# A change to a kernel

A Trainium2 kernel in Tile. Each change is traced through the code before it is run; then its result is given, and at the end why.

## The inputs

From the reference program:

~~~python
D_MODEL = 1024
BATCH = 1
SEQ = 256
DEPTH = 2
HEAD_DIM = 64
N_NSA_HEADS = 8
N_NSA_KV = 2
NSA_GROUP = N_NSA_HEADS // N_NSA_KV
N_FOX_HEADS = 8
MIX_WIDTH = (N_NSA_HEADS + N_FOX_HEADS) * HEAD_DIM
N_BRANCH = 3
CMP_LEN = 32
CMP_STRIDE = 16
CMP_HIDDEN = 256
SEL_BLOCK = 64
SEL_TOPK = 16
WINDOW = 512
Q_BLOCK = 128
SEL_Q_BLOCK = 32
ROPE_THETA = 500000.0
ROPE_DIMS = HEAD_DIM // 4
D_FF = 4 * D_MODEL
NORM_EPS = 1e-6
NEG_INF = -1e30
FORCED_SCORE = 1e4
NSA_Q_COLS = N_NSA_HEADS * HEAD_DIM
KV_COLS = N_NSA_KV * HEAD_DIM
NSA_GATE_COLS = N_NSA_HEADS * N_BRANCH
FOX_COLS = N_FOX_HEADS * HEAD_DIM
FOX_F_COLS = N_FOX_HEADS
COL_SIZES = (NSA_Q_COLS, KV_COLS, KV_COLS, KV_COLS, KV_COLS, KV_COLS, KV_COLS, NSA_GATE_COLS, FOX_COLS, FOX_COLS, FOX_COLS, FOX_F_COLS)
IN_COLS = NSA_Q_COLS + 6 * KV_COLS + NSA_GATE_COLS + 3 * FOX_COLS + FOX_F_COLS
kernel_name = "nsa_fox_hymba_sandwich_trunk"
_drawn_inputs = setup_inputs
def setup_inputs(seed: int = 0) -> dict:
    key = jax.random.key(seed)
    ks = jax.random.split(key, 22)
    f32 = jnp.float32
    nrm = lambda k, shape, fan_in: jax.random.normal(k, shape, f32) * (fan_in ** -0.5)
    small = lambda k, shape, sc: sc * jax.random.normal(k, shape, f32)
    gain = lambda k: 1.0 + 0.05 * jax.random.normal(k, (DEPTH, D_MODEL), f32)
    cmp_in = CMP_LEN * HEAD_DIM
    return {
        "x": jax.random.normal(ks[0], (BATCH, SEQ, D_MODEL), f32),
        "w_in": nrm(ks[1], (DEPTH, D_MODEL, IN_COLS), D_MODEL),
        "b_nsa_gate": small(ks[2], (DEPTH, NSA_GATE_COLS), 0.01),
        "b_forget": jax.random.uniform(ks[3], (DEPTH, N_FOX_HEADS), f32, minval=1.0, maxval=6.0),
        "cmp_pos_k": small(ks[4], (DEPTH, CMP_LEN, HEAD_DIM), 0.1),
        "cmp_w1_k": nrm(ks[5], (DEPTH, cmp_in, CMP_HIDDEN), cmp_in),
        "cmp_b1_k": small(ks[6], (DEPTH, CMP_HIDDEN), 0.01),
        "cmp_w2_k": nrm(ks[7], (DEPTH, CMP_HIDDEN, HEAD_DIM), CMP_HIDDEN),
        "cmp_b2_k": small(ks[8], (DEPTH, HEAD_DIM), 0.01),
        "cmp_pos_v": small(ks[9], (DEPTH, CMP_LEN, HEAD_DIM), 0.1),
        "cmp_w1_v": nrm(ks[10], (DEPTH, cmp_in, CMP_HIDDEN), cmp_in),
        "cmp_b1_v": small(ks[11], (DEPTH, CMP_HIDDEN), 0.01),
        "cmp_w2_v": nrm(ks[12], (DEPTH, CMP_HIDDEN, HEAD_DIM), CMP_HIDDEN),
        "cmp_b2_v": small(ks[13], (DEPTH, HEAD_DIM), 0.01),
        "w_out": nrm(ks[14], (DEPTH, MIX_WIDTH, D_MODEL), MIX_WIDTH),
        "w_up": nrm(ks[15], (DEPTH, D_MODEL, D_FF), D_MODEL),
        "w_down": nrm(ks[16], (DEPTH, D_FF, D_MODEL), D_FF),
        "g_pre_mix": gain(ks[17]),
        "g_post_mix": gain(ks[18]),
        "g_pre_mlp": gain(ks[19]),
        "g_post_mlp": gain(ks[20]),
    }
def setup_inputs(seed=0):
    import zlib
    import numpy as np
    out = dict(_drawn_inputs(seed))
    spreads = {}
    factors = {'b_nsa_gate': 26.762,
     'cmp_pos_k': 6.475,
     'cmp_b1_k': 64.0,
     'cmp_b2_k': 64.0,
     'cmp_b1_v': 8.0,
     'cmp_b2_v': 5.165}
    for name, (base, spread) in spreads.items():
        noise = np.random.default_rng([zlib.crc32(name.encode()), seed]).standard_normal(out[name].shape)
        drawn = base * np.exp(spread * noise) if base else spread * noise
        out[name] = __import__('jax').numpy.asarray(drawn.astype(out[name].dtype))
    for name, factor in factors.items():
        out[name] = (out[name] * factor).astype(out[name].dtype)
    return out
~~~

## The kernel

This version passes the check below.

~~~python
from contextlib import ExitStack
import numpy as np
import concourse.bass as bass
import concourse.tile as tile
from concourse import mybir
F32 = mybir.dt.float32
F32R = mybir.dt.float32r
AF = mybir.ActivationFunctionType
OP = mybir.AluOpType
PSUM = bass.MemoryType.PSUM
P = 128
D = 1024
S = 256
NT = 2
DEPTH = 2
HD = 64
FF = 4096
NIN = 2848
NEG = -1e30
PRIO = 400
EPS = 1e-6
SEGS = ((0, 128, 0), (128, 384, 1))
GELU_C = 1.5957691216057308
C_ID, C_ROPE, C_SID, C_TRI, C_MASK, C_CM, C_M01, C_ROW, C_SEL, C_END = np.cumsum(
    [0, 128, 64, 32, 256, 256, 32, 32, 8, 8]).tolist()
def constants():
    c = np.zeros((P, C_END), np.float32)
    i = np.arange(P)
    c[:, C_ID:C_ID + P] = np.eye(P)
    causal = np.where(i[None, :] <= i[:, None], 0.0, NEG)
    c[:, C_MASK + 128:C_MASK + 256] = causal
    c[:, C_TRI:C_TRI + 128] = i[:, None] <= i[None, :]
    c[:, C_TRI + 128:C_TRI + 256] = 1.0
    inv = np.float32(500000.0) ** (-np.arange(8, dtype=np.float32) * np.float32(2.0) / np.float32(16.0))
    for t in range(NT):
        ang = (i + t * P).astype(np.float32)[:, None] * inv[None, :].astype(np.float32)
        o = C_ROPE + 32 * t
        c[:, o:o + 8] = c[:, o + 8:o + 16] = np.cos(ang)
        c[:, o + 16:o + 24] = -np.sin(ang)
        c[:, o + 24:o + 32] = np.sin(ang)
        ok = (16 * np.arange(16) + 31)[None, :] <= (i + t * P)[:, None]
        c[:, C_CM + 16 * t:C_CM + 16 * t + 16] = np.where(ok, 0.0, NEG)
        c[:, C_M01 + 16 * t:C_M01 + 16 * t + 16] = ok
    for h in range(8):
        c[16 * h:16 * h + 16, C_ROW + h] = 1.0
        c[h, C_SEL + h] = c[64 + h, C_SEL + h] = 1.0
    for m in range(32):
        c[m::32, C_SID + m] = 1.0
    return c
class Weights:
    LOADS, SPLITS = 7, 2
    def __init__(self, nc, pool, units):
        self.nc, self.pool, self.units = nc, pool, units
        self.raw, self.done = {}, {}
        self.loaded = self.cut = 0
    def load(self, upto):
        while self.loaded <= min(upto, len(self.units) - 1):
            i = self.loaded
            self.loaded += 1
            kind, shape, src = self.units[i]
            raw = self.pool.tile([P] + shape, F32, name="wraw", tag="raw", bufs=self.LOADS - self.SPLITS)
            self.nc.sync.dma_start(raw, src)
            self.raw[i] = raw
    def split(self, upto):
        while self.cut <= min(upto, len(self.units) - 1):
            i = self.cut
            self.cut += 1
            kind, shape, src = self.units[i]
            raw = self.raw.pop(i)
            if kind == "raw":
                self.done[i] = raw
                continue
            hi = self.pool.tile([P] + shape, F32R, name="whi", tag="whi", bufs=6)
            lo = self.pool.tile([P] + shape, F32R, name="wlo", tag="wlo", bufs=6)
            self.nc.scalar.activation(hi, raw, AF.Copy)
            self.nc.vector.tensor_sub(lo, raw, hi.bitcast(F32))
            self.done[i] = (hi, lo)
    def get(self, i):
        self.load(i + self.SPLITS)
        self.split(i + self.SPLITS)
        self.load(i + self.LOADS)
        return self.done.pop(i)
def body(tc, A, consts_in, out):
    with ExitStack() as ctx:
        sb = ctx.enter_context(tc.tile_pool(name="sb", bufs=1))
        wp = ctx.enter_context(tc.tile_pool(name="wp", bufs=1))
        pp = ctx.enter_context(tc.tile_pool(name="pp", bufs=1, space=PSUM))
        trunk(tc, A, consts_in, out, sb, wp, pp)
def trunk(tc, A, consts_in, out, sb, wp, pp):
    nc = tc.nc
    def psum(tag):
        return pp.tile([P, 512], F32, name=tag, tag=tag, bufs={"acc": 4, "s": 3, "o": 1}[tag])
    def small(shape, name, bufs=2):
        return sb.tile(shape, F32, name=name, tag=name, bufs=bufs)
    units, index = [], {}
    def add_unit(key, shape, src, kind="split"):
        index[key] = len(units)
        units.append((kind, shape, src))
    PARTS = [(0, 2), (2, 4), (4, 6), (6, 8)]
    FIRST = [(0, 1), (1, 2), (2, 4), (4, 6), (6, 8)]
    parts_of = lambda l, c: FIRST if (l, c) == (0, 0) else PARTS
    CHUNKS = [(512, 1024), (1024, 1312), (0, 512), (1312, 1824), (1824, 2336), (2336, 2848)]
    RIDES = {}
    seq = [(1, 2), (1, 3), (2, 0), (2, 1), (2, 2), (2, 3), (3, 0), (3, 1)]
    for j, cq in enumerate(seq):
        RIDES[cq] = ("kv"[j // 4], j % 4)
    for l in range(DEPTH):
        w_in = A["w_in"][l].rearrange("(k p) n -> p k n", p=P)
        for c, (a, b) in enumerate(CHUNKS):
            for q, (k0, k1) in enumerate(parts_of(l, c)):
                add_unit((l, "in", c, q), [k1 - k0, b - a], w_in[:, k0:k1, a:b])
                if (c, q) in RIDES:
                    s, j = RIDES[c, q]
                    w1 = A["cmp_w1_" + s][l].rearrange("(k p) n -> p k n", p=P)
                    add_unit((l, "w1" + s, j), [4, 256], w1[:, 4 * j:4 * j + 4, :], "raw")
        wo = A["w_out"][l].rearrange("(k p) n -> p k n", p=P)
        for k in range(8):
            add_unit((l, "out", k), [1, D], wo[:, k:k + 1, :])
        wu = A["w_up"][l].rearrange("(k p) n -> p k n", p=P)
        wd = A["w_down"][l].rearrange("(k p) n -> p k n", p=P)
        def up_units(fc):
            for q in range(4):
                add_unit((l, "up", fc, q), [2, 512],
                         wu[:, 2 * q:2 * q + 2, fc * 512:fc * 512 + 512])
        up_units(0)
        for fc in range(8):
            if fc < 7:
                up_units(fc + 1)
            for q in range(4):
                add_unit((l, "dn", fc, q), [1, D], wd[:, 4 * fc + q:4 * fc + q + 1, :])
    W = Weights(nc, wp, units)
    def weight(*key):
        return W.get(index[key])
    nc.scalar.preload_act_table_set("natural_log_exp_and_others")
    X = [sb.tile([P, D], F32, name=f"x{t}") for t in range(NT)]
    cst = sb.tile([P, C_END], F32, name="cst")
    ident = cst[:, C_ID:C_ID + P]
    xin = A["x"][0].rearrange("(t p) d -> t p d", p=P)
    grow = sb.tile([P, D], F32, name="grow", tag="gain", bufs=2)[0:1, :]
    nc.sync.dma_start(grow, A["g_pre_mix"][0:1, :])
    nc.sync.dma_start(cst[:, :P], consts_in[:, :P])
    for n in range(2):
        nc.sync.dma_start(X[0][:, n * 512:n * 512 + 512], xin[0][:, n * 512:n * 512 + 512])
    W.load(1)
    nc.sync.dma_start(X[1], xin[1])
    W.load(3)
    nc.sync.dma_start(cst[:, P:C_TRI], consts_in[:, P:C_TRI])
    W.load(4)
    eps_t = small([P, 1], "eps", 1)
    nc.vector.memset(eps_t, EPS)
    one_t = small([P, 1], "one", 1)
    nc.vector.memset(one_t, 1.0)
    ones_row = small([1, P], "ones_row", 1)
    nc.vector.memset(ones_row, 1.0)
    kst = {}
    kbd = sb.tile([P, 2, 2, 16], F32, name="kbd")
    nc.vector.memset(kbd, 0.0)
    for s in "kv":
        kst[s] = sb.tile([P, 16, 2, 16], F32, name="kst" + s)
        nc.vector.memset(kst[s][:, 8:, :, 15:16], 0.0)
    lf = [sb.tile([P, 72], F32, name=f"lf{t}") for t in range(NT)]
    for t in range(NT):
        nc.vector.memset(lf[t], 0.0)
    def load_gain(name, l):
        g = sb.tile([P, D], F32, name=name, tag="gain", bufs=2)
        nc.sync.dma_start(g, A[name][l].partition_broadcast(P))
        return g
    def load_params(l):
        rows = small([37, P], "rows", 1)
        nc.sync.dma_start(rows, A["rows"][l])
        bias = small([P, 96], "bias")
        nc.sync.dma_start(bias, A["bias"][l].partition_broadcast(P))
        w2t = small([P, 2, 2, 2, HD], "w2", 1)
        nc.sync.dma_start(w2t, A["w2"][l])
        return rows, bias, {"k": w2t[:, 0], "v": w2t[:, 1]}
    tokt = lambda name: sb.tile([P, 512], F32, name=name, tag="tok", bufs=4)
    def mm3(ps, a, b, start, stop, check=True):
        for j, (u, v) in enumerate(((0, 0), (0, 1), (1, 0))):
            nc.tensor.matmul(ps, a[u], b[v], start=start and j == 0, stop=stop and j == 2,
                             skip_group_check=not check)
    def split(src, dst):
        nc.scalar.activation(dst[0], src, AF.Copy)
        nc.vector.tensor_sub(dst[1], src, dst[0].bitcast(F32))
    def rsqrt_into(v, tag):
        y = small([P, 1], tag + "y", 4)
        nc.scalar.activation(y, v, AF.Ln, bias=eps_t)
        nc.scalar.activation(y, y, AF.Exp, scale=-0.5)
        t = small([P, 1], tag + "t", 4)
        nc.vector.tensor_scalar(t, v, EPS, -0.5, op0=OP.add, op1=OP.mult)
        nc.vector.scalar_tensor_tensor(t, y, t, y, op0=OP.mult, op1=OP.mult)
        r = small([P, 1], tag + "r", 4)
        nc.vector.scalar_tensor_tensor(r, t, 1.5, y, op0=OP.add, op1=OP.mult)
        return r
    def rstd_of_x(t, tag):
        junk = small([P, 512], "rl").bitcast(mybir.dt.bfloat16)
        ssq = small([P, 1], tag + "s")
        nc.scalar.activation(junk, X[t], AF.Square, scale=1.0 / 32.0, accum_out=ssq)
        return rsqrt_into(ssq, tag)
    def new_xT():
        return [sb.tile([P, 8, S], F32R, name=f"xT{j}", tag=f"xT{j}", bufs=1) for j in range(2)]
    half = lambda n: slice(n * 512, n * 512 + 512)
    def to_xT(t, n, xg, xT):
        ps = psum("s")
        for k in range(4):
            nc.tensor.transpose(ps[:, k * P:k * P + P], xg[:, k * P:k * P + P], ident)
        split(ps.rearrange("p (k n) -> p k n", k=4), [y[:, 4 * n:4 * n + 4, t * P:t * P + P] for y in xT])
    def pre_gain(g_post, g_next):
        xo = []
        for t in range(NT):
            xo.append(sb.tile([P, D], F32, name="xo", tag="xo", bufs=2))
            nc.vector.tensor_mul(xo[t], X[t], g_next)
        nc.vector.tensor_mul(g_next, g_next, g_post)
        return g_next, xo
    def sandwich(t, acc, g_post, pre=None, xT=None, r4=None, r2=None, store=None):
        sq = small([P, 2], "sq")
        m = small([P, D], "pm", 1)
        mg = small([P, D], "pmg", 1) if pre else None
        for n in range(2):
            junk = small([P, 512], "rl")
            nc.scalar.activation(junk, acc[n], AF.Square, scale=1.0 / 32.0, accum_out=sq[:, n:n + 1])
            if pre:
                nc.vector.tensor_mul(mg[:, half(n)], acc[n], pre[0][:, half(n)])
            else:
                nc.vector.tensor_mul(m[:, half(n)], acc[n], g_post[:, half(n)])
        v = small([P, 1], "ss")
        if r4 is None:
            nc.vector.tensor_add(v, sq[:, 0:1], sq[:, 1:2])
        else:
            nc.vector.tensor_scalar(v, sq[:, 0:1], sq[:, 1:2], r4, op0=OP.add, op1=OP.mult)
        r = rsqrt_into(v, "pn")
        if r2 is not None:
            rr = small([P, 1], "pnrr", 4)
            nc.vector.tensor_mul(rr, r, r2)
            r = rr
        if pre:
            xg = []
            for n in range(2):
                xg.append(tokt("xg"))
                for c in (0, 256):
                    a = n * 512 + c
                    nc.vector.scalar_tensor_tensor(xg[n][:, c:c + 256], mg[:, a:a + 256], r, pre[1][t][:, a:a + 256],
                                                   op0=OP.mult, op1=OP.add)
            yield
            for n in range(2):
                to_xT(t, n, xg[n], xT)
            yield
            for n in range(2):
                nc.vector.tensor_mul(m[:, half(n)], acc[n], g_post[:, half(n)])
        for n in range(2):
            nc.vector.scalar_tensor_tensor(X[t][:, half(n)], m[:, half(n)], r, X[t][:, half(n)],
                                           op0=OP.mult, op1=OP.add)
            if store is not None:
                nc.sync.dma_start(store[:, half(n)], X[t][:, half(n)])
        yield
    def rope(dst, src, t, nh):
        o = C_ROPE + 32 * t
        cc = cst[:, None, o:o + 16].to_broadcast([P, nh, 16])
        ns = cst[:, None, o + 16:o + 24].to_broadcast([P, nh, 8])
        sn = cst[:, None, o + 24:o + 32].to_broadcast([P, nh, 8])
        t1 = small([P, 8, 16], "rope1")[:, :nh, :]
        t2 = small([P, 8, 16], "rope2")[:, :nh, :]
        nc.vector.tensor_mul(t1[:, :, 0:8], src[:, :, 8:16], ns)
        nc.vector.tensor_mul(t1[:, :, 8:16], src[:, :, 0:8], sn)
        nc.vector.tensor_mul(t2, src[:, :, 0:16], cc)
        nc.vector.tensor_add(dst[:, :, 0:16], t2, t1)
    qT_tile = lambda name: sb.tile([P, 4, S], F32, name=name, tag="qT", bufs=3)
    heads = lambda x: x.rearrange("p (h d) -> p h d", d=HD)
    gps = [psum("acc") for n in range(2)]
    for n in range(2):
        nc.tensor.matmul(gps[n], ones_row, grow[:, half(n)], start=True, stop=True)
    xT = new_xT()
    for n in range(2):
        xg = tokt("xg")
        nc.vector.tensor_mul(xg, X[0][:, half(n)], gps[n])
        to_xT(0, n, xg, xT)
    selr = sb.tile([P, 8], F32R, name="selr")
    r_mix = [None, None]
    carry = None
    for l in range(DEPTH):
        first = l == 0
        if first:
            params = load_params(0)
            nc.sync.dma_start(cst[:, C_TRI:], consts_in[:, C_TRI:])
        rows, bias, w2 = params
        smT = small([P, 37], "smT", 1)
        posT = {"k": smT[:, 0:16], "v": smT[:, 16:32]}
        b1T = smT[:, 32:36]
        b2k = smT[:, 36:37]
        kv_tok, kS, kW, q_tok, q_rot = ([None] * 2 for _ in range(5))
        vS, vW, fV, gate = ([None] * 2 for _ in range(4))
        T = {}
        oT = {}
        accs = {}
        def dup(dst, src, r):
            nc.scalar.activation(dst.rearrange("p (h j d) -> p h j d", j=2, d=HD),
                                 heads(src)[:, :, None, :].to_broadcast([P, src.shape[1] // HD, 2, HD]),
                                 AF.Copy, scale=r)
        def evac0(t, ps):
            r = r_mix[t]
            kv_tok[t] = tokt("kv_tok")
            dup(kv_tok[t], ps[:, 0:256], r)
            kS[t] = small([P, 256], "kS")
            dup(kS[t], ps[:, 256:384], r)
            vS[t] = small([P, 128], "vS")
            nc.vector.tensor_scalar(vS[t], ps[:, 384:512], r, None, op0=OP.mult)
            rope(heads(kS[t]), heads(kS[t]), t, 4)
        def evac1(t, ps):
            r = r_mix[t]
            kW[t] = small([P, 256], "kW")
            dup(kW[t], ps[:, 0:128], r)
            z = small([P, 32], "z")
            nc.vector.scalar_tensor_tensor(z, ps[:, 256:288], r, bias[:, 0:32], op0=OP.mult, op1=OP.add)
            vW[t] = small([P, 128], "vW")
            nc.vector.tensor_scalar(vW[t], ps[:, 128:256], r, None, op0=OP.mult)
            zf = z[:, 24:32]
            a = small([P, 8], "absz")
            nc.vector.scalar_tensor_tensor(a, zf, -1.0, zf, op0=OP.mult, op1=OP.max)
            gate[t] = small([P, 24], "gate")
            nc.scalar.activation(gate[t], z[:, 0:24], AF.Exp, scale=-1.0)
            nc.scalar.activation(a, a, AF.Exp, scale=-1.0)
            nc.scalar.activation(a, a, AF.Ln, bias=one_t)
            m = small([P, 8], "minz")
            nc.vector.tensor_scalar(m, zf, 0.0, -8.0, op0=OP.min, op1=OP.mult)
            rope(heads(kW[t]), heads(kW[t]), t, 4)
            nc.vector.tensor_scalar(gate[t], gate[t], 1.0, None, op0=OP.add)
            nc.vector.reciprocal(gate[t], gate[t])
            for o in (0, 64):
                nc.vector.scalar_tensor_tensor(lf[t][:, o:o + 8], a, 8.0, m, op0=OP.mult, op1=OP.add)
        def evac2(t, ps):
            q_tok[t], q_rot[t] = tokt("q_tok"), tokt("q_rot")
            nc.scalar.activation(q_tok[t], ps, AF.Copy, scale=r_mix[t])
            nc.vector.tensor_scalar(q_rot[t], ps, r_mix[t], None, op0=OP.mult)
            rope(heads(q_rot[t]), heads(q_tok[t]), t, 8)
        def evac_tok(name):
            def f(t, ps):
                if name == "fV":
                    fV[t] = sb.tile([P, 512], F32, name="fV", tag="fV", bufs=2)
                    nc.scalar.activation(fV[t], ps, AF.Copy, scale=r_mix[t])
                else:
                    T[name, t] = tokt(name)
                    if t:
                        nc.scalar.activation(T[name, t], ps, AF.Copy, scale=r_mix[t])
                    else:
                        nc.vector.tensor_scalar(T[name, t], ps, r_mix[t], None, op0=OP.mult)
            return f
        def transpose_into(dst, src, t, eng):
            ps = psum("s")
            for j in range(4):
                nc.tensor.transpose(ps[:, j * P:j * P + P], src[:, j * P:j * P + P], ident)
            o = dst[:, :, t * P:t * P + P]
            i = ps.rearrange("p (j n) -> p j n", j=4)
            if eng:
                nc.scalar.activation(o, i, AF.Copy)
            else:
                nc.vector.tensor_copy(o, i)
        def k_transpose(src):
            ps = psum("s")
            for g in range(2):
                for t in range(NT):
                    nc.tensor.transpose(ps[:, g * S + t * P:g * S + t * P + P], src[t][:, g * P:g * P + P], ident)
            kT = small([P, 2, S], "kT")
            nc.scalar.activation(kT, ps.rearrange("p (g n) -> p g n", g=2), AF.Copy)
            return kT
        def gather_blocks(si):
            s = "kv"[si]
            ps = psum("s")
            for g in range(2):
                for t in range(NT):
                    nc.tensor.transpose(ps[:, g * S + t * P:g * S + t * P + P],
                                        kv_tok[t][:, (2 * si + g) * P:(2 * si + g) * P + P], ident)
            for g in range(2):
                src = ps[:, g * S:g * S + S].rearrange("p (c i j) -> p i c j", c=16, j=2)
                for j in range(2):
                    h = slice(j * HD, j * HD + HD)
                    nc.vector.tensor_add(kst[s][h, 0:8, g, :], src[h, :, :, j],
                                         posT[s][h, 0:8, None].to_broadcast([HD, 8, 16]))
                    nc.vector.tensor_add(kst[s][h, 8:16, g, 0:15], src[h, :, 1:16, j],
                                         posT[s][h, 8:16, None].to_broadcast([HD, 8, 15]))
        def hidden_part(s, q):
            if q == 0:
                T["hid"] = psum("o")
            w1 = weight(l, "w1" + s, q)
            for c in range(4):
                i = 4 * q + c
                nc.tensor.matmul(T["hid"][32 * c:32 * c + 32, :256],
                                 kst[s][:, i, :, :].rearrange("p g n -> p (g n)"), w1[:, c, :],
                                 start=q == 0, stop=q == 3, tile_position=(0, 32 * c))
            if q == 3:
                T["hs" + s] = small([P, 256], "hs")
                nc.vector.tensor_copy(T["hs" + s], T["hid"][:, :256])
        def hidden_T(s):
            si = "kv".index(s)
            pT = psum("s")
            for c in range(2):
                nc.tensor.matmul(pT[:, c * 32:c * 32 + 32], T["hs" + s][:, c * P:c * P + P],
                                 cst[:, C_SID:C_SID + 32], start=True, stop=True)
            u = small([P, 2, 32], "gu")
            nc.vector.tensor_add(u, pT[:, :64].rearrange("p (c n) -> p c n", c=2),
                                 b1T[:, 2 * si:2 * si + 2, None].to_broadcast([P, 2, 32]))
            z = small([P, 2, 32], "gz")
            nc.vector.tensor_mul(z, u, u)
            nc.vector.tensor_scalar(z, z, 0.044715, 1.0, op0=OP.mult, op1=OP.add)
            nc.vector.tensor_mul(z, z, u)
            nc.scalar.activation(z, z, AF.Exp, scale=-GELU_C)
            T["gu" + s], T["gz" + s] = u, z
        def hidden_gelu(s):
            u, z = T["gu" + s], T["gz" + s]
            nc.vector.tensor_scalar(z, z, 1.0, None, op0=OP.add)
            nc.vector.reciprocal(z, z)
            h = small([P, 2, 32], "gh")
            nc.vector.tensor_mul(h, u, z)
            T["gh" + s] = h
            if s == "v":
                hv = small([P, 2, 2, 4, 16], "hv", 1)
                for c in range(2):
                    nc.vector.tensor_copy(hv[:, c], h[:, c].rearrange("p (g n) -> p g n", g=2)[
                        :, :, None, :].to_broadcast([P, 2, 4, 16]))
                T["hv"] = hv
        def compressed_k():
            ps = psum("s")
            for c in range(2):
                nc.tensor.matmul(ps[:, 0:32], w2["k"][:, c].rearrange("p j d -> p (j d)"), T["ghk"][:, c, :],
                                 start=c == 0, stop=c == 1)
            for j in range(2):
                hh = slice(j * HD, j * HD + HD)
                nc.vector.tensor_scalar(kbd[hh, :, j, :], ps[hh, 0:32].rearrange("p (g n) -> p g n", g=2),
                                        b2k[hh], None, op0=OP.add)
        def compressed_v():
            ps = psum("s")
            for c in range(2):
                nc.tensor.matmul(ps[:, 0:128], T["hv"][:, c].rearrange("p g r n -> p (g r n)"),
                                 w2["v"][:, c].rearrange("p j d -> p (j d)"), start=c == 0, stop=c == 1)
            vf = small([P, 2, HD], "vf", 1)
            nc.vector.tensor_add(vf, ps[:, 0:128].rearrange("p (j d) -> p j d", j=2),
                                 bias[:, None, 32:96].to_broadcast([P, 2, HD]))
            vbig = small([P, 4, 2, HD], "vbig", 1)
            for p in range(4):
                nc.vector.tensor_mul(vbig[:, p], vf, cst[:, C_ROW + 2 * p:C_ROW + 2 * p + 2, None].to_broadcast(
                    [P, 2, HD]))
            T["vbig"] = vbig
        b8 = lambda x: x.to_broadcast([P, 8, 16])
        def compressed_scores(t):
            ps = psum("s")
            for p in range(4):
                nc.tensor.matmul(ps[:, p * 32:p * 32 + 32], T["qT"][:, p, t * P:t * P + P],
                                 kbd[:, p // 2].rearrange("p j n -> p (j n)"), start=True, stop=True)
            s = small([P, 8, 16], "cs")
            nc.vector.tensor_add(s, ps[:, :128].rearrange("p (h n) -> p h n", h=8),
                                 b8(cst[:, None, C_CM + 16 * t:C_CM + 16 * t + 16]))
            mx = small([P, 8], "cmx")
            nc.vector.tensor_reduce(mx, s, axis=mybir.AxisListType.X, op=OP.max)
            nc.vector.tensor_sub(s, s, b8(mx[:, :, None]))
            nc.scalar.activation(s, s, AF.Exp, scale=0.125)
            T["cs", t] = s
        def compressed_scale(t):
            s = T["cs", t]
            sm = small([P, 8], "csm")
            nc.vector.tensor_reduce(sm, s, axis=mybir.AxisListType.X, op=OP.add)
            nc.vector.reciprocal(sm, sm)
            nc.vector.tensor_mul(sm, sm, gate[t].rearrange("p (h b) -> p h b", b=3)[:, :, 0])
            nc.vector.tensor_mul(s, s, b8(cst[:, None, C_M01 + 16 * t:C_M01 + 16 * t + 16]))
            nc.vector.tensor_mul(s, s, b8(sm[:, :, None]))
        def compressed_T():
            ps2 = psum("s")
            for t in range(NT):
                nc.tensor.transpose(ps2[:, t * P:t * P + P], T["cs", t].rearrange("p h n -> p (h n)"), ident)
            T["pcT"] = small([P, S], "pcT", 1)
            nc.scalar.activation(T["pcT"], ps2[:, :S], AF.Copy)
        def forget_sums():
            ps = psum("s")
            nc.tensor.matmul(ps[:72, :S], lf[0], cst[:, C_TRI:C_TRI + S], start=True, stop=False)
            nc.tensor.matmul(ps[:72, P:S], lf[1], cst[:, C_TRI:C_TRI + P], start=False, stop=True)
            cum = sb.tile([72, S], F32R, name="cum", tag="cum", bufs=1)
            nc.scalar.activation(cum, ps[:72, :S], AF.Copy)
            nc.vector.tensor_sub(cum[64:72], ps[64:72, :S], cum[64:72].bitcast(F32))
            T["cum"] = cum
        def in_chunk(c, evac, by_token=False):
            n = CHUNKS[c][1] - CHUNKS[c][0]
            parts = parts_of(l, c)
            ps = [None, None]
            ws = {}
            def piece(t, k, hi, lo, k0):
                if k == 0:
                    ps[t] = psum("acc")
                mm3(ps[t][:, :n], [y[:, k, t * P:t * P + P] for y in xT], (hi[:, k - k0, :], lo[:, k - k0, :]),
                    k == 0, k == 7)
            if by_token:
                for t in range(NT):
                    for q, (k0, k1) in enumerate(parts):
                        if t == 0:
                            ws[q] = weight(l, "in", c, q)
                        for k in range(k0, k1):
                            piece(t, k, *ws[q], k0)
                            yield
                    evac(t, ps[t])
                    yield
                return
            for q, (k0, k1) in enumerate(parts):
                w = weight(l, "in", c, q)
                for k in range(k0, k1):
                    for t in range(NT):
                        piece(t, k, *w, k0)
                        yield
                if (c, q) in RIDES:
                    hidden_part(*RIDES[c, q])
                    yield
            for t in range(NT):
                evac(t, ps[t])
            yield
        def out_k(k, ts=(0, 1), w=None):
            hi, lo = w or weight(l, "out", k)
            kind = "nsa" if k < 4 else "fox"
            for t in ts:
                for n in range(2):
                    if k == 0:
                        accs[t, n] = psum("acc")
                    mm3(accs[t, n], [oT[kind, j][:, k % 4, t * P:t * P + P] for j in range(2)],
                        (hi[:, 0, half(n)], lo[:, 0, half(n)]), k == 0, k == 7)
                    yield
        done = set()
        def stream():
            def part(name, gen):
                yield from gen
                done.add(name)
            yield from part("c1", in_chunk(1, evac1))
            yield from part("c2", in_chunk(2, evac2))
            yield from part("c3", in_chunk(3, evac_tok("fq")))
            yield from part("c4", in_chunk(4, evac_tok("fk")))
            yield from part("c5", in_chunk(5, evac_tok("fV")))
            for k in range(5):
                while ("o", k) not in done:
                    yield "wait"
                yield from part(("out", k), out_k(k))
        st_gen = stream()
        def fill(n):
            for _ in range(n):
                if next(st_gen, "end") in ("wait", "end"):
                    return
        def fill_to(name):
            while name not in done:
                assert next(st_gen, "end") not in ("wait", "end")
        def scores(e):
            kind, pair, par, (qT, kT, g, br, V, cols) = e[:4]
            h = slice(par * HD, par * HD + HD)
            ps = psum("s")
            for o, n, q0 in ((0, 128, 0), (128, 256, 128)):
                d = ps[:, o:o + n]
                nc.tensor.matmul(d, T[qT][h, pair, q0:q0 + P], T[kT][h, g, 0:n], start=True, stop=kind == "nsa")
                if kind == "fox":
                    i = 2 * pair + par
                    nc.tensor.matmul(d, selr[:72, i:i + 1].to_broadcast([72, P]), T["cum"][:, 0:n],
                                     start=False, stop=True)
            p = small([P, 384], "pr", 3)
            st = small([P, 4], "st", 4)
            for a, b, t in SEGS:
                nc.vector.tensor_tensor_reduce(
                    out=p[:, a:b], in0=ps[:, a:b], in1=cst[:, C_MASK + 256 - (b - a):C_MASK + 256], op0=OP.add, op1=OP.min,
                    scale=-0.125, scalar=3.0e38, accum_out=st[:, t:t + 1])
            for a, b, t in SEGS:
                nc.scalar.activation(p[:, a:b], p[:, a:b], AF.Exp, scale=-1.0, bias=st[:, t:t + 1],
                                     accum_out=st[:, 2 + t:3 + t])
            return p, st
        def scale(e, p, st):
            kind, pair, par, (qT, kT, g, br, V, cols) = e[:4]
            nc.vector.reciprocal(st[:, 2:4], st[:, 2:4])
            for a, b, t in SEGS:
                if br is None:
                    nc.vector.tensor_scalar(p[:, a:b], p[:, a:b], st[:, 2 + t:3 + t], None, op0=OP.mult)
                else:
                    c = 3 * (2 * pair + par) + br
                    nc.vector.tensor_scalar(p[:, a:b], p[:, a:b], st[:, 2 + t:3 + t], gate[t][:, c:c + 1],
                                            op0=OP.mult, op1=OP.mult)
        def probs_T(p, eng):
            ps = psum("s")
            for a in (0, 128, 256):
                nc.tensor.transpose(ps[:, a:a + P], p[:, a:a + P], ident)
            pT = small([P, 384], "prT", 3)
            if eng:
                nc.scalar.activation(pT, ps[:, :384], AF.Copy)
            else:
                nc.vector.tensor_copy(pT, ps[:, :384])
            return pT
        def pv(o, pTs, V, cols, first, last):
            for kb in range(2):
                for par in range(2):
                    h = slice(par * HD, par * HD + HD)
                    c = cols[par]
                    if kb == 0:
                        nc.tensor.matmul(o[h, 0:S], V[0][:, c:c + HD], pTs[par][:, 0:S],
                                         start=first, stop=False, skip_group_check=True)
                    else:
                        nc.tensor.matmul(o[h, P:S], V[1][:, c:c + HD], pTs[par][:, S:S + P],
                                         start=False, stop=last, skip_group_check=True)
        def o_evac(o, kind, pair):
            if (kind, 0) not in oT:
                for j in range(2):
                    oT[kind, j] = sb.tile([P, 4, S], F32R, name="oT", tag=f"act{j}", bufs=2)
            split(o[:, :S], [oT[kind, j][:, pair, :] for j in range(2)])
            done.add(("o", pair + (0 if kind == "nsa" else 4)))
        if first:
            for m in range(2):
                xg = tokt("xg")
                nc.vector.tensor_mul(xg, X[1][:, half(m)], gps[m])
                to_xT(1, m, xg, xT)
            for t in range(NT):
                r_mix[t] = rstd_of_x(t, "rm")
        if first:
            for _ in in_chunk(0, evac0):
                pass
        else:
            with tc.manual_schedule(engines={mybir.EngineType.PE}):
                for n, _ in enumerate(in_chunk(0, evac0, by_token=True)):
                    if n == 6:
                        urgent(carry[1])
                        for t in range(NT):
                            next(carry[t])
                            r_mix[t] = rstd_of_x(t, "rm")
        ps = psum("s")
        nc.tensor.transpose(ps[:, :37], rows, ident[:37, :37])
        nc.vector.tensor_copy(smT, ps[:, :37])
        if first:
            nc.scalar.activation(selr, cst[:, C_SEL:C_SEL + 8], AF.Copy)
        fill(2)
        gather_blocks(0)
        fill(3)
        gather_blocks(1)
        fill(2)
        T["kS"] = k_transpose(kS)
        fill_to("c1")
        fill(3)
        T["kW"] = k_transpose(kW)
        forget_sums()
        fill_to("c2")
        g_post = load_gain("g_post_mix", l)
        g_pre2 = load_gain("g_pre_mlp", l)
        T["qT"], T["qR"] = qT_tile("qT"), qT_tile("qrT")
        fill(2)
        hidden_T("k")
        fill(1)
        for t in range(NT):
            transpose_into(T["qR"], q_rot[t], t, 1)
        fill(1)
        hidden_gelu("k")
        for t in range(NT):
            transpose_into(T["qT"], q_tok[t], t, t)
        fill(1)
        compressed_k()
        nsa_subs = lambda p: [("qR", "kS", p // 2, 1, vS, [(p // 2) * HD] * 2),
                              ("qR", "kW", p // 2, 2, vW, [(p // 2) * HD] * 2)]
        fox_subs = lambda p: [("fqT", "fkT", p, None, fV, [2 * p * HD, 2 * p * HD + HD])]
        flat = []
        for kind, subs in (("nsa", nsa_subs), ("fox", fox_subs)):
            for pair in range(4):
                ss = subs(pair)
                for si, sub in enumerate(ss):
                    for par in range(2):
                        flat.append((kind, pair, par, sub, si == 0, si == len(ss) - 1))
        def fox_T(which):
            T[which + "T"] = qT_tile(which + "T")
            for t in range(NT):
                transpose_into(T[which + "T"], T[which, t], t, t)
        side = {0: lambda: compressed_scores(0), 1: lambda: (compressed_scale(0), compressed_scores(1)),
                2: lambda: compressed_scale(1), 3: compressed_T,
                4: lambda: (fill_to("c3"), hidden_T("v")), 5: lambda: hidden_gelu("v"),
                6: compressed_v, 7: lambda: fox_T("fq"),
                15: lambda: (fill_to("c4"), fox_T("fk")), 17: lambda: fill_to("c5")}
        SIDE_FILL = 1
        st = {}
        o = None
        for i in range(len(flat) + 4):
            if 0 <= i - 1 < len(flat):
                scale(flat[i - 1], *st[i - 1])
            if i < len(flat):
                st[i] = scores(flat[i])
            fill(1 if i < 16 else 1)
            if i in side:
                side[i]()
                fill(1)
            if 0 <= i - 2 < len(flat):
                p = st[i - 2][0]
                st[i - 2] = probs_T(p, i % 2)
            fill(1)
            j = i - 3
            if 0 <= j < len(flat) and flat[j][2] == 1:
                kind, pair, par, sub, first_sub, last_sub = flat[j]
                if first_sub:
                    o = psum("o")
                extra = last_sub and kind == "nsa"
                pv(o, [st.pop(j - 1), st.pop(j)], sub[4], sub[5], first_sub, last_sub and not extra)
                if extra:
                    nc.tensor.matmul(o[:, :S], T["vbig"][:, pair].rearrange("p j d -> p (j d)"), T["pcT"],
                                     start=False, stop=True, skip_group_check=True)
                if last_sub:
                    o_evac(o, kind, pair)
            if i >= 12 or i % 2:
                fill(1)
        for k in range(5):
            fill_to(("out", k))
        pre = pre_gain(g_post, g_pre2)
        wl = [weight(l, "out", k) for k in (5, 6, 7)]
        xT = new_xT()
        def out_last(t, n):
            for k in (5, 6, 7):
                hi, lo = wl[k - 5]
                mm3(accs[t, n], [oT["fox", j][:, k % 4, t * P:t * P + P] for j in range(2)],
                    (hi[:, 0, half(n)], lo[:, 0, half(n)]), False, k == 7)
        def urgent(gen):
            with tc.high_priority(offset=PRIO):
                next(gen)
        pe_order = ExitStack()
        pe_order.enter_context(tc.manual_schedule(engines={mybir.EngineType.PE}))
        steps = [sandwich(t, [accs[t, 0], accs[t, 1]], g_post, pre, xT) for t in range(NT)]
        out_last(0, 0)
        out_last(0, 1)
        urgent(steps[0])
        out_last(1, 0)
        urgent(steps[0])
        out_last(1, 1)
        urgent(steps[1])
        g_post2 = load_gain("g_post_mlp", l)
        last_l = l == DEPTH - 1
        if not last_l:
            gpre = load_gain("g_pre_mix", l + 1)
            params = load_params(l + 1)
        r2s, r4s = [], []
        def row_factors():
            for t in range(NT):
                r = rstd_of_x(t, "rp")
                for tag, rs in (("r2", r2s), ("r4", r4s)):
                    x = small([P, 1], tag, 4)
                    nc.vector.tensor_mul(x, r, r)
                    rs.append(x)
                    r = x
        def up(fc, then=None):
            a = [sb.tile([P, 4, S], F32R, name="aT", tag=f"act{j}", bufs=2) for j in range(2)]
            ps = [psum("s") for _ in range(2)]
            for q in range(4):
                w = weight(l, "up", fc, q)
                for k in (2 * q, 2 * q + 1):
                    for b in range(4):
                        d = ps[b // 2][:, (b % 2) * S:(b % 2) * S + S]
                        mm3(d, [y[:, k % 2, b * P:b * P + P] for y in w], [y[:, k, :] for y in xT],
                            k == 0 and b % 2 == 0, k == 7, check=False)
                if then is not None and q == 1:
                    then()
            for b2 in range(2):
                rl = small([P, 512], "rl")
                nc.scalar.activation(rl, ps[b2], AF.Relu)
                h2 = tokt("h2")
                nc.vector.scalar_tensor_tensor(h2, ps[b2], 0.0, rl, op0=OP.max, op1=OP.mult)
                d = [y[:, 2 * b2:2 * b2 + 2, :].rearrange("p b n -> p (b n)") for y in a]
                nc.scalar.activation(d[0], rl, AF.Square)
                nc.vector.tensor_sub(d[1], h2, d[0].bitcast(F32))
            return a
        def up0():
            a = [sb.tile([P, 4, S], F32R, name="aT", tag=f"act{j}", bufs=2) for j in range(2)]
            ws = [None] * 4
            h2 = [None, None]
            def products(t, ps, k0, k1):
                for k in range(k0, k1):
                    if ws[k // 2] is None:
                        ws[k // 2] = weight(l, "up", 0, k // 2)
                    w = ws[k // 2]
                    mm3(ps, [y[:, k, t * P:t * P + P] for y in xT], [y[:, k % 2, :] for y in w], k == 0, k == 7)
            def square(t, ps):
                rl = small([P, 512], "rl")
                nc.scalar.activation(rl, ps, AF.Relu)
                h2[t] = tokt("h2")
                nc.vector.scalar_tensor_tensor(h2[t], ps, 0.0, rl, op0=OP.max, op1=OP.mult)
            def turn(t):
                ps = psum("s")
                for b in range(4):
                    nc.tensor.transpose(ps[:, b * P:b * P + P], h2[t][:, b * P:b * P + P], ident)
                split(ps.rearrange("p (b n) -> p b n", b=4), [y[:, :, t * P:t * P + P] for y in a])
            ps0 = psum("s")
            products(0, ps0, 0, 7)
            urgent(steps[1])
            products(0, ps0, 7, 8)
            square(0, ps0)
            next(steps[0])
            next(steps[1])
            ps1 = psum("s")
            products(1, ps1, 0, 4)
            turn(0)
            products(1, ps1, 4, 8)
            square(1, ps1)
            return a, lambda: turn(1)
        ys = {}
        act, then = up0()
        for fc in range(8):
            if fc < 7:
                nxt = up(fc + 1, then)
                then = None
            if fc == 0:
                row_factors()
            def down(t, n, k, w):
                if fc == 0 and k == 0:
                    ys[t, n] = psum("acc")
                mm3(ys[t, n], [act[j][:, k, t * P:t * P + P] for j in range(2)],
                    (w[0][:, 0, half(n)], w[1][:, 0, half(n)]), fc == 0 and k == 0, fc == 7 and k == 3)
            if fc < 7:
                for k in range(4):
                    w = weight(l, "dn", fc, k)
                    for t in range(NT):
                        for n in range(2):
                            down(t, n, k, w)
                act = nxt
                continue
            pre = None
            if not last_l:
                xT = new_xT()
                pre = pre_gain(g_post2, gpre)
            ws = [None] * 4
            steps = [sandwich(t, [ys[t, 0], ys[t, 1]], g_post2, pre, xT, r4s[t], r2s[t],
                              out[0].rearrange("(t p) d -> t p d", p=P)[t] if last_l else None) for t in range(NT)]
            for t in range(NT):
                for n in range(2):
                    for k in range(4):
                        if ws[k] is None:
                            ws[k] = weight(l, "dn", fc, k)
                        down(t, n, k, ws[k])
                    if t == 1 and n == 0 and not last_l:
                        urgent(steps[0])
                urgent(steps[t])
            pe_order.close()
            carry = None if last_l else steps
_BIG = ["x", "w_in", "cmp_w1_k", "cmp_w1_v", "w_out", "w_up", "w_down",
        "g_pre_mix", "g_post_mix", "g_pre_mlp", "g_post_mlp"]
def layouts(a):
    r = {k: np.ascontiguousarray(a[k]) for k in _BIG}
    w = r["w_in"]
    r["w_in"] = np.concatenate([w[:, :, :1304], w[:, :, 2840:], w[:, :, 1304:2840]], axis=2)
    r["rows"] = np.concatenate([a["cmp_pos_k"].reshape(DEPTH, 16, P), a["cmp_pos_v"].reshape(DEPTH, 16, P),
                                a["cmp_b1_k"].reshape(DEPTH, 2, P), a["cmp_b1_v"].reshape(DEPTH, 2, P),
                                np.concatenate([a["cmp_b2_k"]] * 2, axis=1).reshape(DEPTH, 1, P)], axis=1)
    r["bias"] = np.concatenate([a["b_nsa_gate"], a["b_forget"], a["cmp_b2_v"]], axis=1)
    w2 = [a[k].reshape(DEPTH, 2, P, 1, HD).transpose(0, 2, 1, 3, 4) for k in ("cmp_w2_k", "cmp_w2_v")]
    r["w2"] = np.stack([np.concatenate([x, x], axis=3) for x in w2], axis=2)
    r["consts"] = constants()
    return {k: np.ascontiguousarray(v) for k, v in r.items()}
def kernel(**inputs):
    import concourse.bacc as bacc
    from concourse.bass_utils import run_bass_kernel_spmd
    nc = bacc.Bacc("TRN2", target_bir_lowering=False, num_devices=1)
    arrays, aps = {}, {}
    for name, a in layouts({k: np.asarray(v) for k, v in inputs.items()}).items():
        arrays[f"in_{name}_dram"] = a
        aps[name] = nc.dram_tensor(f"in_{name}_dram", a.shape, F32, kind="ExternalInput").ap()
    out = nc.dram_tensor("out_0_dram", (1, S, D), F32, kind="ExternalOutput").ap()
    with tile.TileContext(nc) as tc:
        body(tc, aps, aps["consts"], out)
    r = run_bass_kernel_spmd(nc, [arrays], core_ids=[0])
    return r.results[0]["out_0_dram"]
~~~

## The check

Each version is built for the chip and then run in the instruction-level simulator with its race detector on. The run must end, and the outputs must be finite and agree with the reference within bounds. A version can fail by a data race, a semaphore race, a deadlock, NaN or inf, wrong values, a read of memory that it has not written, or a refusal by the build. The simulator fills memory that was never written with NaN and refuses most reads of bytes that still belong to an earlier tile. Tile gives a tile its slot at its first write; tiles of one tag take their slots in the order in which the code first writes them, while other ready work may be reordered; a deadlock over slots is found when the kernel is built.

## Change 1, to the kernel above

~~~diff
--- before.py
+++ after.py
@@ -18,6 +18,7 @@
 NIN = 2848
 NEG = -1e30
 PRIO = 400
+ORDERED = {mybir.EngineType.PE, mybir.EngineType.DVE, mybir.EngineType.Activation}
 EPS = 1e-6
 SEGS = ((0, 128, 0), (128, 384, 1))
 GELU_C = 1.5957691216057308
@@ -608,7 +609,7 @@
             for _ in in_chunk(0, evac0):
                 pass
         else:
-            with tc.manual_schedule(engines={mybir.EngineType.PE}):
+            with tc.manual_schedule(engines=ORDERED):
                 for n, _ in enumerate(in_chunk(0, evac0, by_token=True)):
                     if n == 6:
                         urgent(carry[1])
@@ -708,7 +709,7 @@
             with tc.high_priority(offset=PRIO):
                 next(gen)
         pe_order = ExitStack()
-        pe_order.enter_context(tc.manual_schedule(engines={mybir.EngineType.PE}))
+        pe_order.enter_context(tc.manual_schedule(engines=ORDERED))
         steps = [sandwich(t, [accs[t, 0], accs[t, 1]], g_post, pre, xT) for t in range(NT)]
         out_last(0, 0)
         out_last(0, 1)
~~~

### Trace

1. The diff, by hunk.
   - Hunk 1 adds the set `ORDERED`, holding PE, DVE and Activation. It touches no buffer.
   - Hunk 2 passes `ORDERED` to the schedule around layer 1's `in_chunk(0, evac0, by_token=True)`. That region touches tags `acc` (4 slots), `s` (3), `tok`, `pm` (1), `whi`/`wlo` (6) and the carried `sandwich` generators.
   - Hunk 3 passes `ORDERED` to `pe_order`, from `out_last` through the last `down`. Tags: `s`, `acc`, `pm`, `pmg`, `rl`, `act0/1`, `whi`/`wlo`.
   - No shape, index, constant or operand changes.

2. What the change means. Before, only PE kept the order of the code, and DVE and ACT work that was ready could run ahead. Now all three keep code order. When all slots of its tag are held, a tile's first write waits for the release of an earlier tile, and a release waits for all its accessors. The danger is a first write that precedes, in code, the last reader of the tile whose slot it needs.

3. Are the weight slots safe in `pe_order`? `wl` gets k=5, 6, 7, and `split(i + self.SPLITS)` reaches two further: five pairs out of 6. `up0` holds four `ws` plus two ahead: six of 6. The first split beyond that comes with `up(1)`, after `products(1, ps1, 4, 8)`. At fc=7 four `dn` pairs plus two make six, and all `down` calls precede the next get. These fit in code order.

4. Are `pm` and `pmg`, one slot each, safe? `mg` of t=0 is read into `xg` in phase 1 of `steps[0]`, before phase 1 of `steps[1]` writes its own. `m` is first written in phase 3, with `next(steps[0])` complete before `next(steps[1])`. Program order serves both.

5. Does `s` hold within `up0`? `ps0` is open while `urgent(steps[1])` turns two halves, so three banks are in use. The later `turn(0)` has `ps1` open and `ps0` already read by `square(0, ps0)`. `up(1)` holds two banks, and `then` takes the third. Three slots suffice.

6. Does layer 0's `acc` turnover hold? `ys[t, n] = psum("acc")` is first written at fc=0 in `down`, after both phase 3 calls in `up0` read `accs`. Those reads precede it in DVE code order too, so this place is clear.

7. The carry into layer 1. At fc=7 of layer 0, `urgent(steps[0])` runs phases 1 and 2, and `urgent(steps[1])` runs phase 1. Phase 3 of both remains in `carry`. It contains `nc.vector.tensor_mul(m[:, half(n)], acc[n], g_post[:, half(n)])`, so all of `ys[0,0]`, `ys[0,1]`, `ys[1,0]`, `ys[1,1]` still have a reader to come. They fill all 4 `acc` slots.

8. Layer 1's trips. n=0: `piece(0, 0, ...)` does `ps[t] = psum("acc")`, and its first matmul is the fifth `acc` tile. It needs a `ys` slot. Trips n=1 to 5 are k=1 to 5; n=6 is k=6. Only then does the loop body call `urgent(carry[1])`, and after it `next(carry[t])`, the phase 3 reads.

9. Can phase 3 still run before that first matmul? On DVE, phase 3 of t=0 now follows `urgent(carry[1])`, whose `to_xT` ends in `split`: `nc.vector.tensor_sub(dst[1], src, ...)`. Its `src` is the PSUM tile filled by `nc.tensor.transpose` in that same call. On PE those transposes follow the seven pieces k=0 to 6.

10. The ring therefore closes. Matmul k=0 waits for an `acc` slot; the slot waits for a phase 3 multiply; the multiply waits in DVE order behind the `tensor_sub`; the `tensor_sub` waits for the transposes; the transposes wait in PE order behind matmul k=0. Before the change DVE could take the multiply early, since it needs only `acc`, `g_post` and a free `pm`.

11. Could `tc.high_priority` break it? It wraps only `urgent(carry[1])`, while `next(carry[t])` is outside it, and the transposes already sit behind the pieces under PE's fixed order. The Trainium skill's PSUM page gives 8 banks per partition, and the pools take 4+3+1, so no spare `acc` bank exists.

12. Weighing. No new access, operand or value appears, so races and wrong numbers have no source. The ring in step 10 does not depend on timing: every edge is a slot, data or fixed-order edge. The forecast is a deadlock over `acc` slots, found when the kernel is built, at the start of layer 1. The remaining doubt is the exact behaviour of `manual_schedule`, whose lines are left out.

Verdict before the run: it deadlocks (chance of passing: 5 in 100).

### Result

The version deadlocked.

~~~text
DeadlockException: Deadlock detected!
Tile acc_3511 (needed by I-3512, InstMatmult from kernel.py::180) is waiting for a slot of tag 'acc' (without tag= or offset=, a tile's tag is its name) of pool 'pp' (bufs=4); all of that tag's slots are held by acc_2036, acc_2040, acc_2044, acc_2048.
Tile whi_3651 (needed by I-3653, InstActivation from kernel.py::76) is waiting for a slot of tag 'whi' (without tag= or offset=, a tile's tag is its name) of pool 'wp' (bufs=6); all of that tag's slots are held by whi_3379, whi_3388, whi_3505, whi_3518, whi_3530, whi_3542.
Tile wraw_3655 (needed by I-3656, InstDMACopy from kernel.py::63) is waiting for a slot of tag 'raw' of pool 'wp' (bufs=5); all of that tag's slots are held by wraw_3392, wraw_3509, wraw_3522, wraw_3534, wraw_3546.
Tile g_pre_mlp_3961 (needed by I-3962, InstDMACopy from kernel.py::167) is waiting for a slot of tag 'gain' of pool 'sb' (bufs=2); all of that tag's slots are held by g_post_mix_3959, g_post_mlp_1734.
If the tiles on a line above must be live at the same time, raise bufs= for their tag or give some of them another tag.
  line 851, in kernel: with tile.TileContext(nc) as tc:
~~~

## Trying a fix

Steps 7 to 10 found it: `acc_3511` is layer 1's first piece, and `acc_2036`, `acc_2040`, `acc_2044`, `acc_2048` are the four `ys` tiles awaiting phase 3. Token 0's phase 3 needs no later transpose, so it can precede the pieces and free two slots.

~~~diff
--- before.py
+++ after.py
@@ -611,9 +611,10 @@
         else:
             with tc.manual_schedule(engines=ORDERED):
+                next(carry[0])
                 for n, _ in enumerate(in_chunk(0, evac0, by_token=True)):
                     if n == 6:
                         urgent(carry[1])
+                        next(carry[1])
                         for t in range(NT):
-                            next(carry[t])
                             r_mix[t] = rstd_of_x(t, "rm")
         ps = psum("s")
~~~

Phase 3 of `carry[0]` now comes first on DVE and frees two `acc` slots, one for each chunk 0 accumulator. `carry[1]` keeps its place, with its transposes behind seven pieces. Both `xo` tiles were already made from the old `X`, and `pm` is used in turn. The weight count stays at four held plus two ahead, six of 6. The remaining risk is a hidden ring in layer 1's later ordered region, which resembles layer 0's. Chance of passing: 88 in 100.

The patched version passed the check.

The run confirms that the ring is gone and that the ordered regions it had hidden, layer 1's `pe_order` among them, build and give right values; the patched version was not run on a chip. The patch cures the fault and keeps `ORDERED` in both places. Token 0's phase 3 now stands, in DVE's code order, ahead of the weight splits that layer 1's `in_chunk` issues. The splits of that chunk's first two parts already stand ahead of it, since layer 0's last `get` cuts two units further.

## Why change 1 failed

The rule that decides the case is in the check's text: a tile takes its slot at its first write, so under fixed order, when all of a tag's slots are held, the last readers of its old tiles may not all stand behind work that needs that write. Before the change only PE was ordered, and DVE could run the phase 3 multiplies while the first piece waited for its slot.

On a chip. The build stops while the instructions are being ordered, so no program exists and nothing reaches a chip.

The trace in hindsight. Steps 7 to 10 decided it and hold: four `ys` banks live, a fifth `acc` tile at k=0, and phase 3 placed behind transposes that follow pieces k=0 to 6.

The open doubt in step 12, how `manual_schedule` treats DVE and Activation, rested on left-out lines; the result fits code order for DVE. Steps 3 to 6, which cleared the weights, `pm`, `s` and layer 0's `acc` turnover, are consistent with the patched version passing under the same ordered set. Step 4 is too broad in one place: `m` is first written in phase 3 only where `pre` is given. Layer 1's last `sandwich` has no `pre` and writes `m` in its single phase, where token 0's call still comes before token 1's, so the conclusion stands. The `whi`, `raw` and `gain` waits were not forecast.

To carry over. When a change fixes code order on further engines, check for each full tag whether the last readers of its old tiles stand, on their engine, behind work that needs the new tile's first write. Look especially at generators carried past the point where that first write is issued.
